# A change to a kernel

A Trainium2 kernel in Tile. Each change is traced through the code before it is run; then its result is given, and at the end why.

## The inputs

From the reference program:

~~~python
D_MODEL = 1024
BATCH = 1
SEQ = 1024
DEPTH = 1
GRID_W = 64
CTX_LEN = 256
D_FOURIER = 256
FOURIER_GROUPS = 4
D_CONV = 256
CONV_WIDTH = 31
N_NA_HEADS = 8
NA_HEAD_DIM = 64
D_NA = N_NA_HEADS * NA_HEAD_DIM
WIN_ROWS = 8
WIN_COLS = 16
QKV_START = D_FOURIER + 2 * D_CONV
KV_START = QKV_START + D_NA
D_IN = QKV_START + 3 * D_NA
D_MIX = D_FOURIER + D_CONV + D_NA
D_FF = 4 * D_MODEL
N_MOD = 6
RMS_EPS = 1e-6
LN_EPS = 1e-5
HEAD_DIM = 64
POOL_WIDTH = D_MODEL // 4
POOL_WINDOWS = (2, 4, 8, 16)
POOL_GROUPS = len(POOL_WINDOWS)
POOL_GROUP_DIM = POOL_WIDTH // POOL_GROUPS
ATTN_WIDTH = D_MODEL - POOL_WIDTH
ATTN_HEADS = ATTN_WIDTH // HEAD_DIM
DILATION_CFG = ((128, 1), (512, 4), (2048, 16))
N_DIL = len(DILATION_CFG)
HEADS_PER_DIL = ATTN_HEADS // N_DIL
ATTN_OUT_WIDTH = HEADS_PER_DIL * HEAD_DIM
IN_PROJ_WIDTH = POOL_WIDTH + 3 * ATTN_WIDTH
OUT_PROJ_WIDTH = POOL_WIDTH + ATTN_OUT_WIDTH
ROT_DIM = HEAD_DIM // 4
ROPE_THETA = 500000.0
D_FF_2 = 11 * D_MODEL // 4
def setup_inputs(seed=0):
    out = dict(first_inputs(seed))
    for name, value in second_inputs(seed + 1).items():
        if name != "x":
            out[name + "_2"] = value
    return out
def setup_inputs(seed=0):
    import zlib
    import numpy as np
    out = dict(_drawn_inputs(seed))
    spreads = {}
    factors = {'norm1_g': 2.893,
     'conv_dw_b': 8.0,
     'conv_norm_g': 4.961,
     'conv_norm_b': 23.723,
     'conv_pw_b': 8.0,
     'na_rpb': 8.0,
     'b_pool_2': 5.262,
     'conv_b_2': 8.0}
    for name, (base, spread) in spreads.items():
        noise = np.random.default_rng([zlib.crc32(name.encode()), seed]).standard_normal(out[name].shape)
        drawn = base * np.exp(spread * noise) if base else spread * noise
        out[name] = __import__('jax').numpy.asarray(drawn.astype(out[name].dtype))
    for name, factor in factors.items():
        out[name] = (out[name] * factor).astype(out[name].dtype)
    return out
~~~

## The kernel

This version passes the check below. Parts that the changes do not touch are left out, as marked.

~~~python
from contextlib import ExitStack
import numpy as np
import concourse.bass as bass
import concourse.tile as tile
from concourse import mybir
F32 = mybir.dt.float32
F32R = mybir.dt.float32r
I32 = mybir.dt.int32
AF = mybir.ActivationFunctionType
ALU = mybir.AluOpType
AX = mybir.AxisListType
PSUM = bass.MemoryType.PSUM
DRAM = bass.MemoryType.DRAM
P = 128
S = 1024
D = 1024
KT = 8
H = 512
NCTX = 256
# ... lines 20 to 37 left out
def _tw(w):
    k, m = w.shape
    return np.ascontiguousarray(
        w.reshape(k // P, P, m // P, P).transpose(2, 1, 0, 3).reshape(m // P, P, k)
    )
def _nw(w, cols):
    k, m = w.shape
    a = w.reshape(k // 256, 2, P, m // cols, cols).transpose(3, 0, 2, 1, 4)
    return np.ascontiguousarray(a.reshape(m // cols, k // 256, P, 2 * cols))
def _kw(w, kc, mc):
    k, m = w.shape
    a = w.reshape(k // (kc * P), kc, P, m // mc, mc).transpose(0, 3, 2, 1, 4)
    return np.ascontiguousarray(a.reshape(k // (kc * P), m // mc, P, kc * mc))
def shape_constants():
    n = np.arange(512, dtype=np.float64)
# ... lines 53 to 55 left out
    dft = dft.reshape(2, 2, 4, P, 512).transpose(0, 2, 3, 1, 4).reshape(2, 4, P, 1024)
    m = np.arange(64, dtype=np.float64)
    a64 = 2.0 * np.pi * np.mod(np.outer(m, m), 64) / 64.0
    blk = np.zeros((2, P, P))
    for g in range(2):
        blk[0, 64 * g:64 * g + 64, 64 * g:64 * g + 64] = np.cos(a64)
        blk[1, 64 * g:64 * g + 64, 64 * g:64 * g + 64] = np.sin(a64)
    rowm = np.full((8, 16, 2, 12), 1.0e30)
    colm = np.full((8, 16, 3, 32), 1.0e30)
    for rh in range(2):
        for b in range(8):
            r = 8 * rh + b
            r0 = min(max(r - 4, 0), 8) - 4 * rh
            rowm[b, :, rh, r0:r0 + 8] = 0.0
    for ct, (qc, kc) in enumerate([(0, 0), (16, 8), (48, 32)]):
        for i in range(16):
            c = qc + i
            c0 = min(max(c - 8, 0), 48) - kc
            colm[:, i, ct, c0:c0 + 16] = 0.0
# ... lines 75 to 92 stand in the diff
    }
def prepare(i):
    a = {k: np.asarray(v) for k, v in i.items()}
    out = dict(shape_constants())
    out["xT"] = np.ascontiguousarray(a["x"][0].T.reshape(KT, P, 2, H).transpose(2, 1, 0, 3).reshape(2, P, KT * H))
    out["pos"] = np.ascontiguousarray(a["positions_2"][0].reshape(KT, P).T)
    out["ctxT"] = np.ascontiguousarray(
        a["ctx"][0].T.reshape(KT, P, NCTX).transpose(1, 0, 2).reshape(P, KT * NCTX))
    vec = []
    for n, w in VECS:
        v = a[n]
        if n == "conv_dw_w":
            v = np.ascontiguousarray(v[0].reshape(31, 2, P).transpose(2, 1, 0)).reshape(P, 62)
        elif n == "conv_w_2":
            v = np.ascontiguousarray(v[0].reshape(3, 22, P).transpose(2, 0, 1)).reshape(P, 66)
        else:
            v = _cols(v)
        vec.append(v)
    out["vec"] = np.ascontiguousarray(np.concatenate(vec, axis=1))
    out["ada"] = _nw(a["ada_w"][0], 512)
    out["ada2"] = _nw(a["w_ada_2"][0], 512)
    out["w_in_t"] = _tw(np.ascontiguousarray(a["w_in"][0][:, :1792]))
    out["w_in_v"] = _nw(np.ascontiguousarray(a["w_in"][0][:, 1792:]), 512)
    out["w_fourier"] = np.ascontiguousarray(a["w_fourier"][0].reshape(2, P, 256))
    out["conv_pw"] = _tw(a["conv_pw_w"][0])
    r = np.zeros((8, RPB_HEAD), a["na_rpb"].dtype)
    rv = np.zeros((8, 15, 32), a["na_rpb"].dtype)
    rv[:, :, :31] = a["na_rpb"][0]
    r[:, RPB_PAD:RPB_PAD + 480] = rv.reshape(8, 480)
# ... lines 122 to 127 left out
    qkv = np.ascontiguousarray(w[:, 256:]).reshape(D, 3, 3, 256).transpose(0, 2, 1, 3).reshape(D, 9 * 256)
    out["w_qkv2"] = _kw(np.ascontiguousarray(qkv), 4, 256)
    wp = np.zeros((2, P, P), a["w_pool_2"].dtype)
# ... lines 131 to 138 left out
def body(tc, A, stop=99, dbg=None):
    with ExitStack() as es:
        _body(tc, tc.nc, A, es, stop, dbg or {})
def _body(tc, nc, A, es, stop, dbg):
    def pool(name, bufs=1, space=None, side=None, st=None):
        kw = {}
        if space is not None:
            kw["space"] = space
        if side is not None:
            kw["side"] = side
        if space is not DRAM:
            kw["reuse_waits"] = "tile"
        return (st or es).enter_context(tc.tile_pool(name=name, bufs=bufs, **kw))
    E = {}
    def mmt():
        return E["mm"].tile([P, H], F32, tag="mm", name="mm")
    def auxt():
        return E["aux"].tile([P, H], F32, tag=E["auxtag"], name="aux")
    def banks(st, n_mm, n_aux):
        E["mm"] = pool("psmm", bufs=n_mm, space=PSUM, st=st)
        E["aux"] = pool("psaux", bufs=n_aux, space=PSUM, st=st) if n_aux else E["mm"]
        E["auxtag"] = "aux" if n_aux else "mm"
    dma = nc.sync.dma_start
# ... lines 162 to 164 left out
    pl = nc.gpsimd
    mm = nc.tensor.matmul
    def f(t):
        return t.bitcast(F32)
    def flat(t):
        n = len(t.shape) - 1
        names = " ".join("abcde"[:n])
        return t.rearrange(f"p {names} -> p ({names})") if n > 1 else t
    dram = pool("dram", space=DRAM)
    const = pool("const")
    acts = pool("acts")
    tmp = pool("tmp", bufs=2)
# ... lines 177 to 179 left out
    def V(name):
        o, w = VOFF[name]
        return vec[:, o:o + w]
    AH = acts.tile([P, KT, S], F32R, name="AH")
    AL = acts.tile([P, KT, S], F32R, name="AL")
    def atile(k, h):
        return AH[:, k, h * H:(h + 1) * H], AL[:, k, h * H:(h + 1) * H]
    def half(h, ks=range(KT)):
        return [atile(k, h) for k in ks]
    cst = const.tile([P, NC], F32, name="cst")
    ident = cst[:, 0:P]
# ... lines 191 to 196 left out
    col_d = const.tile([P, 1], F32, name="col_d")
# ... lines 198 to 200 left out
    mod2 = const.tile([P, 48], F32, name="mod2")
# ... lines 202 to 205 left out
        pl.tensor_scalar(out=h, in0=r, scalar1=1.0, scalar2=0.0, op0=ALU.mult, op1=ALU.add)
        E["lo"].tensor_tensor(out=l, in0=r, in1=f(h), op=ALU.subtract)
    E["lo"] = pl
    class Weights:
        def __init__(self, st, bufs_raw=3, bufs=4):
            self.raw = pool("wraw", bufs=bufs_raw, st=st)
            self.sp = pool("wsp", bufs=bufs, st=st)
        def load(self, src, width=1024):
            r = self.raw.tile([P, width], F32, tag="wr", name="wr")
            dma(r, src)
            h = self.sp.tile([P, width], F32R, tag="wh", name="wh")
            l = self.sp.tile([P, width], F32R, tag="wl", name="wl")
            split(h, l, r)
            return h, l
    W = Weights(es, 2, 4)
    def mm3(ps, wh, wl, xh, xl, start, stop_):
        mm(ps, wh, xh, start=start, stop=False)
        mm(ps, wh, xl, start=False, stop=False)
        E["last"] = mm(ps, wl, xh, start=False, stop=stop_)
    def mods_acc(src, g, v, wpool, apool=None):
        accs = [(apool or stg).tile([P, H], F32, tag=z, name="macc", bufs=2) for z in ("kh", "kl")]
# ... lines 227 to 236 left out
        pl.tensor_tensor(out=accs[0], in0=accs[0], in1=accs[1], op=ALU.add)
# ... lines 238 to 245 left out
    def mods_two(g, wpool):
# ... lines 247 to 253 left out
        row = tmp.tile([P, H], F32, tag="t2", name="mrow", bufs=3)
        act(row[0:2, :], ps[0:2, :], AF.Copy)
        pt = auxt()
# ... lines 257 to 259 left out
        for v, dst in enumerate((mod, modc)):
            dve.tensor_tensor(out=dst[:, 4 * g:4 * g + 4], in0=pv_[:, v], in1=V("ada_b")[:, 4 * g:4 * g + 4],
                              op=ALU.add)
    def rstd_core(v, nb):
        q = tmp.tile([P, 2, 4], F32, tag="rq", name="rq")
        y, t = q[:, 0, :nb], q[:, 1, :nb]
        act(t, v, AF.Sqrt)
        dve.reciprocal(out=y, in_=t)
        dve.scalar_tensor_tensor(out=t, in0=v, scalar=-0.5, in1=y, op0=ALU.mult, op1=ALU.mult)
        dve.tensor_tensor(out=t, in0=t, in1=y, op=ALU.mult)
        dve.scalar_tensor_tensor(out=y, in0=t, scalar=1.5, in1=y, op0=ALU.add, op1=ALU.mult)
        return y
    def spread(y, nb, w):
        dg = tmp.tile([P, H], F32, tag="t2", name="dg", bufs=3)
        for b in range(nb):
            dve.tensor_scalar(out=dg[:, b * P:(b + 1) * P], in0=ident, scalar1=y[:, b:b + 1], scalar2=None,
                              op0=ALU.mult)
        pr = auxt()[:, :w]
        i_ = mm(pr, ones, dg[:, :w], start=True, stop=True)
        return pr, i_
    def colsum(accs, col, w, eps):
        nb = w // P
# ... lines 282 to 288 left out
    def rstd_of(accs, col, eps, w=H):
        v, nb, _ = colsum(accs, col, w, eps)
        return spread(rstd_core(v, nb), nb, w)[0]
    class SumSq:
        def __init__(self, w=H, tag="nacc", pool_=None, engs=(0,)):
            self.accs = {e: (pool_ or tmp).tile([P, H], F32, tag=f"{tag}{e}", name=tag)[:, :w] for e in engs}
            self.seen = set()
            self.n = 0
            self.w = w
            self.engs = engs
        def add(self, x, scale=None):
            kw = {} if scale is None else {"scale": scale}
            e = self.engs[self.n % len(self.engs)]
            acc = self.accs[e]
            if e not in self.seen:
                act(acc, x, AF.Square, **kw)
                self.seen.add(e)
            else:
                sq = tmp.tile([P, H], F32, tag="t2", name="nsq", bufs=3)[:, :self.w]
                act(sq, x, AF.Square, **kw)
                (dve, pl)[e].tensor_tensor(out=acc, in0=acc, in1=sq, op=ALU.add)
            self.n += 1
        def all(self):
            return list(self.accs.values())
    def modnorm(x, r, a, sh, hi, lo, w=H):
        u = tmp.tile([P, H], F32, tag="t2", name="nu", bufs=3)[:, :w]
        dve.scalar_tensor_tensor(out=u, in0=x, scalar=a, in1=r, op0=ALU.mult, op1=ALU.mult)
        act(hi, u, AF.Identity, bias=sh)
        dve.scalar_tensor_tensor(out=lo, in0=u, scalar=sh, in1=f(hi), op0=ALU.add, op1=ALU.subtract)
    def scales(dst, m_, o, g):
        for k in range(KT):
            dve.scalar_tensor_tensor(out=dst[:, k:k + 1], in0=m_[:, o + k:o + k + 1], scalar=1.0,
                                     in1=g[:, k:k + 1], op0=ALU.add, op1=ALU.mult)
    def dbg_act(name, ks=range(KT), fix=None):
        if name in dbg:
            for h in range(2):
                for k in ks:
                    hi, lo = atile(k, h)
                    t = tmp.tile([P, H], F32, name="dt", tag="t2", bufs=3)
                    if fix and fix(k):
                        a_, b_ = fix(k)
# ... lines 330 to 345 left out
    XS = dram.tile([KT, P, S], F32, name="XS")
    a1 = const.tile([P, 2, KT], F32, name="a1")
    def proj_t(wh, wl, xt, nk=KT, n=H):
        p_ = mmt()[:, :n]
# ... lines 350 to 355 left out
    with ExitStack() as sa:
# ... lines 357 to 369 left out
        with ExitStack() as sx:
# ... lines 371 to 373 left out
            def norm1(h):
# ... lines 375 to 378 left out
                ss = SumSq(engs=(0, 1))
# ... lines 380 to 388 left out
            for q in range(2):
                for g in (2 + q, q):
                    mods_two(g, aw)
                ks = range(4 * q, 4 * q + 4)
# ... lines 393 to 418 left out
        def q_proj(pr, ps=None):
            wq = W.load(A["w_in_t"][6 + pr])
            for h in range(2):
                p_ = ps.tile([P, H], F32, tag="fill", name="fill") if ps else mmt()
# ... lines 423 to 439 left out
            u0 = tmp.tile([P, H], F32, tag="t2", name="u0", bufs=3)
# ... lines 441 to 443 left out
                us = tmp.tile([P, H], F32, tag="t2", name="us", bufs=3)
# ... lines 445 to 453 left out
        with ExitStack() as sx:
            cx = pool("cxp", side="right", st=sx).tile([P, KT, NCTX], F32, name="cx")
            dma(flat(cx), A["ctxT"])
            ss = SumSq(NCTX, engs=(0, 1))
# ... lines 458 to 510 left out
        for ct in range(2):
# ... lines 512 to 517 left out
        def conv_tail():
# ... lines 519 to 535 left out
            for h in range(2):
                v_, nb, i_ = colsum([vp[:, ct, hs[h]] for ct in range(2)], col_c, H, 1.0e-5)
# ... lines 538 to 560 left out
        for _ in q_proj(0):
# ... lines 562 to 576 left out
        for _ in tail:
# ... lines 578 to 583 left out
        with ExitStack() as sb:
# ... lines 585 to 587 left out
            obank = psm.tile([P, H], F32, name="obank", bufs=1)
# ... lines 589 to 598 left out
            def load_head(hd):
                pr, e = divmod(hd, 2)
                rows = slice(64 * e, 64 * e + 64)
                qs = b2.tile([P, 8, P], F32R, tag="qs", name="qs")
                ks = b2.tile([P, 16, 64], F32R, tag="ks", name="ks")
# ... lines 604 to 619 left out
            live = {}
            den = {}
            def qk(n):
                hd, t = divmod(n, 8)
                rh, c = divmod(t, 4)
                qs, ks, kl, kcs, kcl, vw, vx = heads[hd]
                c0 = (0, 8, 24, 32)[c]
                r0 = 4 * rh
                s_ = psm.tile([P, 1024], F32, tag="s", name="s", bufs=3)
                cb, sl_ = s_[:, 256:512], s_[:, 512:896]
# ... lines 630 to 636 left out
                st_ = b2.tile([P, 1], F32, tag="st", name="st", bufs=4)
# ... lines 638 to 642 left out
            def tr(n):
                s_, p_, vw, vx = live[n]
                tp = s_[:, 256:896].rearrange("p (a b) -> p a b", a=5)
                pt = b2.tile([P, 5, P], F32, tag="pt", name="pt")
# ... lines 647 to 651 left out
            def pv(n):
# ... lines 653 to 655 left out
                pt, vw, vx = live.pop(n)
                o_ = obank[:, c * 64:c * 64 + 64]
# ... lines 658 to 667 left out
            def emit_o(pr, rh):
                kh, kl = hilo()
                for j in range(2):
                    tp = obank[:, 256:512]
# ... lines 672 to 683 left out
            fill = fillers()
# ... lines 685 to 759 left out
    if "mix" in dbg:
        for h in range(2):
            for k in range(KT):
                hi, lo = atile(k, h)
# ... lines 764 to 766 left out
                t2 = tmp.tile([P, H], F32, name="dt", tag="t2", bufs=3)
# ... lines 768 to 774 left out
    def group(wt_pairs, acts_, nk, n=H):
        p_ = mmt()[:, :n]
# ... lines 777 to 783 left out
    def rope_tables(rp):
        pi_ = rp.tile([P, KT], I32, name="posi")
        dma(pi_, A["pos"])
# ... lines 787 to 789 left out
        a_ = rp.tile([P, KT, 8], F32, name="ang")
        for t in range(KT):
            dve.tensor_scalar(out=a_[:, t], in0=invf, scalar1=pf[:, t:t + 1], scalar2=None, op0=ALU.mult)
        c_, parts = 2.0 * np.pi, []
        for _ in range(4):
            e_ = np.floor(np.log2(c_)) - 11
            q_ = np.floor(c_ / 2.0 ** e_) * 2.0 ** e_
            parts.append(float(q_))
# ... lines 798 to 802 left out
        for i in range(3):
            dve.tensor_scalar(out=k_, in0=a_, scalar1=float(1.0 / (2.0 * np.pi)), scalar2=None, op0=ALU.mult)
            if i < 2:
                dve.tensor_copy(out=ki, in_=k_)
                dve.tensor_copy(out=k_, in_=ki)
            else:
                dve.tensor_scalar(out=k_, in0=k_, scalar1=12582912.0, scalar2=None, op0=ALU.add)
                dve.tensor_scalar(out=k_, in0=k_, scalar1=-12582912.0, scalar2=None, op0=ALU.add)
            dve.tensor_copy(out=kr, in_=k_)
            dve.tensor_tensor(out=kl, in0=k_, in1=f(kr), op=ALU.subtract)
            for p_ in parts:
                for z in (f(kr), kl):
                    dve.scalar_tensor_tensor(out=a_, in0=z, scalar=-p_, in1=a_, op0=ALU.mult, op1=ALU.add)
        dve.tensor_scalar(out=a_, in0=a_, scalar1=3.1415925, scalar2=-3.1415925, op0=ALU.min, op1=ALU.max)
        act(sin, a_, AF.Sin)
        dve.scalar_tensor_tensor(out=k_, in0=a_, scalar=-1.0, in1=a_, op0=ALU.mult, op1=ALU.max)
# ... lines 819 to 825 stand in the diff
        for h in range(2):
            dma(flat(X[:, h]), A["xT"][h])
        with ExitStack() as sb:
            banks(sb, 6, 2)
            ct_ = pool("ctmp", st=sb)
            with ExitStack() as sr:
                rope_tables(pool("rope", side="right", st=sr))
            hh = pool("hh", bufs=9, st=sb)
            def norm2(h, ss):
                r = rstd_of(ss.all(), col_d, 1.0e-6)
                for k in range(KT):
                    modnorm(X[:, h, k], r, a2[:, 0, k:k + 1], mod[:, 24 + k:25 + k], *atile(k, h))
            sums = [SumSq(), SumSq()]
            order = (2, 3, 4, 5, 6, 7, 0, 1)
            for mp in range(4):
                ws = [W.load(A["w_out"][2 * mp + j]) for j in range(2)]
                mods(A["ada"], 6 + mp, 0, mod, V("ada_b"), W.raw)
                if mp == 3:
                    scales(a2[:, 0], mod, 32, V("norm2_g"))
                for h in range(2):
                    for j in range(2):
                        m = 2 * mp + j
                        tc_ = tcols(ws[j], KT)
                        p_ = group([tc_[k] for k in order],
                                   [[mview(k, z) for z in atile(k, h)] for k in order], KT)
                        dve.scalar_tensor_tensor(out=X[:, h, m], in0=p_, scalar=mod[:, 16 + m:17 + m],
                                                 in1=X[:, h, m], op0=ALU.mult, op1=ALU.add)
                        sums[h].add(X[:, h, m])
                    if mp == 3:
                        norm2(h, sums[h])
            if "x1" in dbg:
                for h in range(2):
                    for k in range(KT):
                        dma(dbg["x1"][k * P:(k + 1) * P, h * H:(h + 1) * H], X[:, h, k])
# ... lines 860 to 862 left out
            def up1(ms):
                ws = [W.load(A["w1"][m]) for m in ms]
                for h in range(2):
                    for m, w in zip(ms, ws):
                        p_ = group(tcols(w, KT), half(h), KT)
                        r = tmp.tile([P, H], F32, tag="t2", name="r", bufs=3)
                        act(r, p_, AF.Relu)
                        s = ct_.tile([P, H], F32, tag="hs", name="hs")
                        pl.tensor_tensor(out=s, in0=r, in1=r, op=ALU.mult)
                        a_ = hh.tile([P, H], F32R, tag="hh", name="hh")
                        b_ = hh.tile([P, H], F32R, tag="hl", name="hl")
                        act(a_, r, AF.Square)
                        dve.tensor_tensor(out=b_, in0=s, in1=f(a_), op=ALU.subtract)
                        hid[m, h] = (a_, b_)
            def down1(c, last):
                ws = []
                for mp in range(4):
                    ws.append(W.load(A["w2"][c, mp]))
                    if not last:
                        for h in range(2):
                            down_m(c, mp, ws[mp], h)
                if last:
                    for h in range(2):
                        for mp in range(4):
                            down_m(c, mp, ws[mp], h)
                        finish1(h)
            def down_m(c, mp, w, h):
                for j in range(2):
                    m = 2 * mp + j
                    p_ = group([(w[0][:, k * 256 + j * P:k * 256 + (j + 1) * P],
                                 w[1][:, k * 256 + j * P:k * 256 + (j + 1) * P]) for k in range(4)],
                               [hid[4 * c + k, h] for k in range(4)], 4)
                    dve.scalar_tensor_tensor(out=X[:, h, m], in0=p_, scalar=mod[:, 40 + m:41 + m],
                                             in1=X[:, h, m], op0=ALU.mult, op1=ALU.add)
                    if c == 7:
                        fsum[h][0].add(X[:, h, m])
                        fsum[h][1].add(X[:, h, m], scale=V("final_norm_g")[:, m:m + 1])
            fsum = [[SumSq(), SumSq(tag=f"nacc2{h}", pool_=ct_, engs=(1,))] for h in range(2)]
# ... lines 901 to 918 stand in the diff
            for g in (10, 11):
                mods(A["ada"], g, 0, mod, V("ada_b"), W.raw)
            for c in range(8):
                if c < 7:
                    up1((4 * c + 4,))
                if c < 6:
                    mods(A["ada2"], 2 * c, 2, mod2, V("b_ada_2"), W.raw)
                if c == 2:
                    scales(a2[:, 1], mod2, 8, V("g_pre_mix_2"))
                    dve.tensor_tensor(out=a2[:, 1], in0=a2[:, 1], in1=V("final_norm_g"), op=ALU.mult)
                down1(c, c == 7)
                if c < 7:
                    up1((4 * c + 5,))
                    if c < 6:
                        mods(A["ada2"], 2 * c + 1, 2, mod2, V("b_ada_2"), W.raw)
                    up1((4 * c + 6, 4 * c + 7))
    dbg_act("h2")
# ... lines 936 to 947 stand in the diff
            if g == 1:
                b, r = divmod(t, 4)
                return slice(512 * b + r, 512 * b + r + 4 * 127 + 1, 4)
            return slice(t, t + 8 * 127 + 1, 8)
        def keys(g, t):
            if g == 0 and t > 0:
                return slice((t - 1) * P, (t + 1) * P), 2
# ... lines 955 to 988 stand in the diff
                    xh, xl = AH[:, k, sl], AL[:, k, sl]
                    wh, wl = (z[:, (k % 4) * 256:(k % 4 + 1) * 256] for z in wq[w_][k // 4])
                    mm(p_, xh, wh, start=(k == 0), stop=False)
                    mm(p_, xh, wl, start=False, stop=False)
                    mm(p_, xl, wh, start=False, stop=(k == KT - 1))
                if len(pend) > 1 or (pend and w_ == 2):
                    trans()
                if w_ == 2:
# ... lines 997 to 1020 stand in the diff
                outs[g, t] = d2.tile([P, 4, 66], F32, tag="ot", name="ot", bufs=4)
            ot = outs[g, t]
# ... lines 1023 to 1085 stand in the diff
                dve.tensor_tensor(out=s_[:, g:g + 1], in0=q[:, 1 + g:2 + g], in1=d_[g], op=ALU.mult)
# ... lines 1087 to 1105 stand in the diff
            for j in range(2):
                nc.tensor.transpose(tp[:, j * P:(j + 1) * P], flat(acc)[:, j * P:(j + 1) * P], ident)
            src = tp[:, 0:256].rearrange("p (a b) -> p a b", a=2)
# ... lines 1109 to 1129 stand in the diff
            full, top = slice(0, P), slice(64, P)
            B, C = bc[:, 0], bc[:, 1]
            for ct in range(2):
                dbl(B, u[:, ct], 1, full)
                if ct == 0:
                    dbl(C, B, 2, top)
                else:
                    dbl(C, B, 2, full)
# ... lines 1138 to 1218 stand in the diff
    with ExitStack() as sf:
        banks(sf, 6, 2)
        yp = pool("yp", st=sf)
        Y = yp.tile([P, 2, KT, H], F32, name="Y3")
        gp = pool("gp", bufs=2, st=sf)
        hp = pool("hp", bufs=6, st=sf)
        cw = V("conv_w_2")
        cb = V("conv_b_2")
        hid = {}
        def up2(js):
            ws = [(W.load(A["w_up"][j]), W.load(A["w_up"][22 + j])) for j in js]
            Gs = []
            for j in js:
                G = gp.tile([P, 2 + S], F32, tag="G", name="G")
                pl.memset(G[:, 0:2], 0.0)
                Gs.append(G)
            for h in range(2):
                for j, (wg, wv), G in zip(js, ws, Gs):
                    p_ = group(tcols(wg, KT), half(h), KT)
                    act(G[:, 2 + h * H:2 + (h + 1) * H], p_, AF.Copy)
                    C = gp.tile([P, H], F32, tag="C", name="C", bufs=2)
                    act(C, p_, AF.Identity, scale=cw[:, 44 + j:45 + j], bias=cb[:, j:j + 1])
# ... lines 1241 to 1247 left out
                    a_ = hp.tile([P, H], F32R, tag="hh", name="hh")
                    b_ = hp.tile([P, H], F32R, tag="hl", name="hl")
                    act(a_, C, AF.Copy)
                    dve.tensor_tensor(out=b_, in0=C, in1=f(a_), op=ALU.subtract)
                    hid[j, h] = (a_, b_)
        def down_m(c, w, m, h):
            o_ = (m % 4) * P
# ... lines 1255 to 1276 left out
        def down2(c):
            ws = [W.load(A["w_down"][c, q]) for q in range(2)]
# ... lines 1279 to 1298 left out
def kernel(**inputs):
# ... lines 1300 to 1302 left out
    arrays, A = {}, {}
    for name, a in prepare(inputs).items():
        arrays[f"in_{name}_dram"] = a
        A[name] = nc.dram_tensor(f"in_{name}_dram", a.shape, mybir.dt.from_np(a.dtype), kind="ExternalInput").ap()
    A["out"] = nc.dram_tensor("out_0_dram", OUT, F32, kind="ExternalOutput").ap()
# ... lines 1308 to 1311 left out
~~~

## The check

Each version is built for the chip and then run in the instruction-level simulator with its race detector on. The run must end, and the outputs must be finite and agree with the reference within bounds. A version can fail by a data race, a semaphore race, a deadlock, NaN or inf, wrong values, a read of memory that it has not written, or a refusal by the build. The simulator fills memory that was never written with NaN and refuses most reads of bytes that still belong to an earlier tile. Tile gives a tile its slot at its first write; tiles of one tag take their slots in the order in which the code first writes them, while other ready work may be reordered; a deadlock over slots is found when the kernel is built. The race detector takes semaphore waits and drains, with what follows from them, as order. Queue order serves between TensorE's matmuls and transposes, except in the row-tile case below; on another engine it does not order a compute instruction's write after an earlier compute instruction's read, whatever the distance. It also counts as data races, when nothing orders them, two engines on one PSUM bank and 32-partition quadrant, reads included; two matmuls from different row tiles of one tiling mode into one bank and quadrant; and two Pool instructions in which different Q7 cores both read or both write the same 16 partitions, the cores being counted from each operand's start partition. A wait on an engine's compute instruction covers its earlier compute instructions. Most reads of SBUF or PSUM bytes last written under another tensor's name are refused, padding included.

## Change 1, to the kernel above

~~~diff
--- before.py
+++ after.py
@@ -75,18 +75,18 @@
     i = np.arange(P)[:, None]
     j = np.arange(2 * P)[None, :]
     dist = P + i - j
-    m2a = np.where((dist >= 0) & (dist <= P), 0.0, -1.0e30)
+    m2a = np.where((dist >= 0) & (dist <= P), 0.0, 1.0e30)
     d2 = i - j[:, :P]
-    m2b = np.where((d2 >= 0) & (d2 % 2 == 0), 0.0, -1.0e30)
-    t = np.arange(S, dtype=np.float64)
-    rc = np.zeros((2, P, S))
+    m2b = np.where((d2 >= 0) & (d2 % 2 == 0), 0.0, 1.0e30)
+    t = np.arange(16, dtype=np.float64)
+    rc = np.zeros((2, P, 16))
     for g, w in enumerate((2, 4, 8, 16)):
         rc[g // 2, 64 * (g % 2):64 * (g % 2) + 64] = 1.0 / np.minimum(t + 1.0, float(w))
     invf = np.float32(500000.0) ** (-np.arange(0, 16, 2, dtype=np.float32) / np.float32(16))
     cst = np.concatenate([np.eye(P), blk[0], blk[1], m2a, m2b, np.tile(invf, (P, 1))], axis=1)
     return {
         "dft": np.ascontiguousarray(dft, dtype=np.float32),
-        "rcnt": np.ascontiguousarray(rc.transpose(1, 0, 2).reshape(P, 2 * S), dtype=np.float32),
+        "rcnt": np.ascontiguousarray(rc.transpose(1, 0, 2).reshape(P, 32), dtype=np.float32),
         "cst": np.ascontiguousarray(cst, dtype=np.float32),
         "rowm": np.ascontiguousarray(rowm.reshape(P, 24)[::-1], dtype=np.float32),
         "colm": np.ascontiguousarray(colm.reshape(P, 96)[::-1], dtype=np.float32),
@@ -819,7 +819,6 @@
         dve.tensor_scalar(out=k_, in0=k_, scalar1=-1.0, scalar2=float(np.pi / 2), op0=ALU.mult, op1=ALU.add)
         act(cos, k_, AF.Sin)
     a2 = const.tile([P, 2, KT], F32, name="a2")
-    R1 = const.tile([P, 2, 4], F32, name="R1")
     with ExitStack() as sx:
         xp = pool("xp", st=sx)
         X = xp.tile([P, 2, KT, H], F32, name="X")
@@ -901,18 +900,21 @@
             def finish1(h):
                 v1, nb, _ = colsum(fsum[h][0].all(), col_d, H, 1.0e-6)
                 v2, _, _ = colsum(fsum[h][1].all(), col_d, H, 0.0)
-                y1 = rstd_core(v1, nb)
+                y1 = tmp.tile([P, 4], F32, tag="ry", name="ry")
+                dve.tensor_copy(out=y1, in_=rstd_core(v1, nb))
                 t = tmp.tile([P, 4], F32, tag="rt", name="rt")
-                dve.tensor_copy(out=R1[:, h], in_=y1)
                 dve.tensor_tensor(out=t, in0=v2, in1=y1, op=ALU.mult)
                 dve.tensor_tensor(out=t, in0=t, in1=y1, op=ALU.mult)
                 dve.tensor_scalar(out=t, in0=t, scalar1=1.0e-6, scalar2=None, op0=ALU.add)
                 y2 = rstd_core(t, nb)
-                dve.tensor_tensor(out=t, in0=y2, in1=R1[:, h], op=ALU.mult)
+                dve.tensor_tensor(out=t, in0=y2, in1=y1, op=ALU.mult)
                 r = spread(t, nb, H)[0]
                 for k in range(KT):
                     modnorm(X[:, h, k], r, a2[:, 1, k:k + 1], mod2[:, k:k + 1], *atile(k, h))
+                r = spread(y1, nb, H)[0]
                 for k in range(KT):
+                    dve.scalar_tensor_tensor(out=X[:, h, k], in0=X[:, h, k], scalar=V("final_norm_g")[:, k:k + 1],
+                                             in1=r, op0=ALU.mult, op1=ALU.mult)
                     dma(XS[k, :, h * H:(h + 1) * H], X[:, h, k])
             up1((0, 1))
             up1((2, 3))
@@ -936,12 +938,20 @@
     if stop <= 6:
         return
     OG = dram.tile([2, S, 264], F32, name="OG")
+    a3 = const.tile([P, 3, KT], F32, name="a3")
     with ExitStack() as sd:
-        banks(sd, 3, 0)
-        psd = pool("psd", bufs=2, space=PSUM, st=sd)
-        qkv = pool("qkv", bufs=2, st=sd)
+        qkv = pool("qkv", st=sd)
         d2 = pool("d2", bufs=2, st=sd)
+        ps_ = sd.enter_context(ExitStack())
+        banks(ps_, 3, 0)
+        psd = pool("psd", bufs=3, space=PSUM, st=ps_)
         T = {}
+        buf = {1: 0, 2: 1, 0: 0}
+        for j in range(2):
+            for nm in "qk":
+                T[nm, j] = None
+        def big(nm, shape, name):
+            return qkv.tile(shape, F32, tag=nm, name=name)
         def tok(g, t):
             if g == 0:
                 return slice(t * P, (t + 1) * P)
@@ -955,34 +965,28 @@
             if g == 1 and t > 3:
                 return slice(t - 4, t - 4 + 4 * 255 + 1, 4), 2
             return tok(g, t), 1
-        def proj2(g, first=False):
+        pend = []
+        def trans():
+            g, w_, t, nat = pend.pop(0)
+            dst = T[g, "qkv"[w_]]
+            tp = mmt()
+            for j in range(2):
+                nc.tensor.transpose(tp[:, j * P:(j + 1) * P], flat(nat)[:, j * P:(j + 1) * P], ident)
+            src = tp[:, 0:256].rearrange("p (a b) -> p a b", a=2)
+            if t % 2:
+                act(dst[:, :, t * P:(t + 1) * P], src, AF.Copy)
+            else:
+                dve.tensor_copy(out=dst[:, :, t * P:(t + 1) * P], in_=src)
+        def proj2(g, seq):
             wq = {}
-            def load(w_):
-                wq[w_] = [W.load(A["w_qkv2"][kc, 3 * g + w_]) for kc in range(2)]
-                nm = "qkv"[w_]
-                T[g, nm] = qkv.tile([P, 2, S] if w_ < 2 else [P, KT, 256], F32, tag=nm + "T", name=nm + "T")
-            load(0)
-            if first:
-                load(1)
-            seq = [(w_, t) for w_ in range(3) for t in range(KT)]
-            if first:
-                seq = [(w_, t) for hh_ in range(2) for w_ in range(2) for t in range(4 * hh_, 4 * hh_ + 4)]
-                seq += [(2, t) for t in range(KT)]
-            pend = []
-            def trans():
-                w_, t, nat = pend.pop(0)
-                dst = T[g, "qkv"[w_]]
-                tp = mmt()
-                for j in range(2):
-                    nc.tensor.transpose(tp[:, j * P:(j + 1) * P], flat(nat)[:, j * P:(j + 1) * P], ident)
-                src = tp[:, 0:256].rearrange("p (a b) -> p a b", a=2)
-                if t % 2:
-                    act(dst[:, :, t * P:(t + 1) * P], src, AF.Copy)
-                else:
-                    dve.tensor_copy(out=dst[:, :, t * P:(t + 1) * P], in_=src)
-            for w_, t in seq:
+            for n_, (w_, t) in enumerate(seq):
                 if w_ not in wq:
-                    load(w_)
+                    wq[w_] = [W.load(A["w_qkv2"][kc, 3 * g + w_]) for kc in range(2)]
+                    if len(wq) > 2:
+                        wq.pop(next(iter(wq)))
+                    nm = "qkv"[w_]
+                    if (g, nm) not in T:
+                        T[g, nm] = big(nm + str(buf[g]), [P, 2, S] if w_ < 2 else [P, KT, 256], nm + "T")
                 p_ = mmt()[:, :256]
                 for k in range(KT):
                     sl = tok(g, t) if w_ == 2 else slice(t * P, (t + 1) * P)
@@ -997,24 +1001,25 @@
                     act(T[g, "v"][:, t], p_, AF.Copy)
                 else:
                     nat = d2.tile([P, 4, 64], F32, tag="nat", name="nat", bufs=4)
-                    act(flat(nat), p_, AF.Copy, scale=0.125 if w_ == 0 else 1.0)
+                    act(flat(nat), p_, AF.Copy, scale=-0.125 if w_ == 0 else 1.0)
                     rt = d2.tile([P, 4, 4, 8], F32, tag="rt", name="rt")
                     cb = cos[:, t:t + 1, :].to_broadcast([P, 4, 8])
                     sb_ = sin[:, t:t + 1, :].to_broadcast([P, 4, 8])
                     t1, t2 = nat[:, :, 0:8], nat[:, :, 8:16]
-                    e_ = pl
-                    e_.tensor_tensor(out=rt[:, 0], in0=t1, in1=cb, op=ALU.mult)
-                    e_.tensor_tensor(out=rt[:, 1], in0=t2, in1=sb_, op=ALU.mult)
-                    e_.tensor_tensor(out=rt[:, 2], in0=t2, in1=cb, op=ALU.mult)
-                    e_.tensor_tensor(out=rt[:, 3], in0=t1, in1=sb_, op=ALU.mult)
-                    e_.tensor_tensor(out=t1, in0=rt[:, 0], in1=rt[:, 1], op=ALU.subtract)
-                    e_.tensor_tensor(out=t2, in0=rt[:, 2], in1=rt[:, 3], op=ALU.add)
-                    pend.append((w_, t, nat))
+                    pl.tensor_tensor(out=rt[:, 0], in0=t1, in1=cb, op=ALU.mult)
+                    pl.tensor_tensor(out=rt[:, 1], in0=t2, in1=sb_, op=ALU.mult)
+                    pl.tensor_tensor(out=rt[:, 2], in0=t2, in1=cb, op=ALU.mult)
+                    pl.tensor_tensor(out=rt[:, 3], in0=t1, in1=sb_, op=ALU.mult)
+                    pl.tensor_tensor(out=t1, in0=rt[:, 0], in1=rt[:, 1], op=ALU.subtract)
+                    pl.tensor_tensor(out=t2, in0=rt[:, 2], in1=rt[:, 3], op=ALU.add)
+                    pend.append((g, w_, t, nat))
+                if n_ == len(seq) - 1:
+                    while pend:
+                        trans()
                 yield
-            while pend:
-                trans()
         live = {}
         outs = {}
+        accs = {}
         def qk2(n):
             g, t, j = n
             if j == 0:
@@ -1023,63 +1028,65 @@
             rows = slice(64 * (j % 2), 64 * (j % 2) + 64)
             ksl, nk = keys(g, t)
             w = nk * P
-            s_ = psd.tile([P, 256], F32, tag="s", name="s")[:, :w]
-            mm(s_, T[g, "q"][rows, j // 2, tok(g, t)], T[g, "k"][rows, j // 2, ksl], start=True, stop=True)
+            s_ = psd.tile([P, 2, 256], F32, tag="s", name="s")
+            mm(s_[:, 0, :w], T[g, "q"][rows, j // 2, tok(g, t)], T[g, "k"][rows, j // 2, ksl], start=True, stop=True)
             mask = cst[:, 640:768] if g == 2 else cst[:, 640 - w:640]
-            ss_ = d2.tile([P, 256], F32, tag="ss", name="ss")[:, :w]
-            dve.tensor_tensor_reduce(out=ss_, in0=s_, in1=mask, scale=1.0, scalar=-3.0e38,
-                                     op0=ALU.add, op1=ALU.max, accum_out=ot[:, j, 65:66])
-            nm_ = d2.tile([P, 1], F32, tag="nm", name="nm", bufs=4)
-            dve.tensor_scalar(out=nm_, in0=ot[:, j, 65:66], scalar1=-1.0, scalar2=None, op0=ALU.mult)
-            p_ = d2.tile([P, 256], F32, tag="p", name="p")[:, :w]
-            act(p_, ss_, AF.Exp, bias=nm_, accum_out=ot[:, j, 64:65])
-            live[n] = (p_, nk)
+            p_ = d2.tile([P, 256], F32, tag="p", name="p", bufs=3)[:, :w]
+            dve.tensor_tensor_reduce(out=p_, in0=s_[:, 0, :w], in1=mask, scale=1.0, scalar=3.0e38,
+                                     op0=ALU.add, op1=ALU.min, accum_out=ot[:, j, 65:66])
+            act(p_, p_, AF.Exp, bias=ot[:, j, 65:66], scale=-1.0, accum_out=ot[:, j, 64:65])
+            live[n] = (s_, p_, nk)
         def tr2(n):
             g, t, j = n
-            p_, nk = live[n]
-            tp = psd.tile([P, 2, P], F32, tag="t", name="t")
+            s_, p_, nk = live[n]
+            w = nk * P
             pt = d2.tile([P, 2, P], F32, tag="pt", name="pt")
             for i in range(nk):
-                nc.tensor.transpose(tp[:, i], p_[:, i * P:(i + 1) * P], ident)
+                nc.tensor.transpose(s_[:, 1, i * P:(i + 1) * P], p_[:, i * P:(i + 1) * P], ident)
             if j % 2:
-                act(pt[:, :nk], tp[:, :nk], AF.Copy)
+                act(flat(pt)[:, :w], s_[:, 1, :w], AF.Copy)
             else:
-                dve.tensor_copy(out=pt[:, :nk], in_=tp[:, :nk])
+                dve.tensor_copy(out=flat(pt)[:, :w], in_=s_[:, 1, :w])
             live[n] = (pt, nk)
-        obank = psd.tile([P, 2, 4, 64], F32, name="obank", bufs=1)
+        obs = {}
         def pv2(n):
             g, t, j = n
             pt, nk = live.pop(n)
-            o_ = obank[:, t % 2]
+            if j == 0:
+                if g == 0:
+                    og = []
+                    for i in (1, 2):
+                        z = d2.tile([P, 4, 66], F32, tag=f"og{i}", name="og")
+                        dma(flat(z), OG[i - 1, t * P:(t + 1) * P, :])
+                        og.append(z)
+                    outs["m", t] = og
+                obs[g, t] = psd.tile([P, 4, 64], F32, tag="o", name="o", bufs=2)
+            o_ = obs[g, t]
             for i in range(nk):
                 vt = t if i == nk - 1 else (t - 1 if g == 0 else t - 4)
                 mm(o_[:, j], pt[:, i], T[g, "v"][:, vt, 64 * j:64 * j + 64], start=(i == 0), stop=(i == nk - 1))
             if j == 3:
-                ot = outs[g, t]
+                obs.pop((g, t))
+                ot = outs.pop((g, t))
                 act(ot[:, :, 0:64], o_, AF.Copy)
                 if g > 0:
-                    outs.pop((g, t))
                     sl = tok(g, t)
                     st_ = sl.step or 1
                     dma(bass.AP(tensor=OG.tensor, offset=OG.offset + ((g - 1) * S + sl.start) * 264,
                                 ap=[[st_ * 264, P], [1, 264]]), ot.rearrange("p a b -> p (a b)"))
                 else:
-                    merge(t)
-        def merge(t):
-            o0 = outs.pop((0, t))
-            og = [o0]
-            for g in (1, 2):
-                o_ = d2.tile([P, 4, 66], F32, tag=f"og{g}", name="og")
-                dma(flat(o_), OG[g - 1, t * P:(t + 1) * P, :])
-                og.append(o_)
+                    merge(t, ot)
+        def merge(t, ot):
+            og = [ot] + outs.pop(("m", t))
+            e_ = dve if t % 4 == 3 else pl
             q = d2.tile([P, 6, 4], F32, tag="mg", name="mg")
             M = q[:, 0:1]
             m_ = [o_[:, :, 65:66].rearrange("p a b -> p b a") for o_ in og]
             d_ = [o_[:, :, 64:65].rearrange("p a b -> p b a") for o_ in og]
-            dve.tensor_tensor(out=M, in0=m_[0], in1=m_[1], op=ALU.max)
-            dve.tensor_tensor(out=M, in0=M, in1=m_[2], op=ALU.max)
+            dve.tensor_tensor(out=M, in0=m_[0], in1=m_[1], op=ALU.min)
+            dve.tensor_tensor(out=M, in0=M, in1=m_[2], op=ALU.min)
             for g in range(3):
-                dve.tensor_tensor(out=q[:, 1 + g:2 + g], in0=m_[g], in1=M, op=ALU.subtract)
+                dve.tensor_tensor(out=q[:, 1 + g:2 + g], in0=M, in1=m_[g], op=ALU.subtract)
             act(flat(q[:, 1:4]), flat(q[:, 1:4]), AF.Exp)
             s_ = d2.tile([P, 3, 4], F32, tag="mg2", name="mg2")
             for g in range(3):
@@ -1087,19 +1094,15 @@
             dve.tensor_tensor(out=q[:, 4:5], in0=s_[:, 0:1], in1=s_[:, 1:2], op=ALU.add)
             dve.tensor_tensor(out=q[:, 4:5], in0=q[:, 4:5], in1=s_[:, 2:3], op=ALU.add)
             dve.reciprocal(out=q[:, 5:6], in_=q[:, 4:5])
+            acc = d2.tile([P, 4, 64], F32, tag="macc2", name="macc2", bufs=3)
             for g in range(3):
                 dve.tensor_tensor(out=q[:, 1 + g:2 + g], in0=q[:, 1 + g:2 + g], in1=q[:, 5:6], op=ALU.mult)
-            acc = d2.tile([P, 4, 64], F32, tag="macc2", name="macc2")
-            for j in range(4):
-                for g in range(3):
-                    w_ = q[:, 1 + g, j:j + 1]
-                    if g == 0:
-                        dve.tensor_scalar(out=acc[:, j], in0=og[g][:, j, 0:64], scalar1=w_, scalar2=None, op0=ALU.mult)
-                    else:
-                        dve.scalar_tensor_tensor(out=acc[:, j], in0=og[g][:, j, 0:64], scalar=w_, in1=acc[:, j],
-                                                 op0=ALU.mult, op1=ALU.add)
+                wb = q[:, 1 + g].to_broadcast([P, 4, 64])
+                z = acc if g == 0 else og[g][:, :, 0:64]
+                e_.tensor_tensor(out=z, in0=og[g][:, :, 0:64], in1=wb, op=ALU.mult)
+                if g:
+                    e_.tensor_tensor(out=acc, in0=acc, in1=z, op=ALU.add)
             accs[t] = acc
-        accs = {}
         def merge_out(t):
             acc = accs.pop(t)
             tp = mmt()
@@ -1109,21 +1112,20 @@
             act(AH[:, 2:4, t * P:(t + 1) * P], src, AF.Copy)
             dve.tensor_tensor(out=AL[:, 2:4, t * P:(t + 1) * P], in0=src, in1=f(AH[:, 2:4, t * P:(t + 1) * P]),
                               op=ALU.subtract)
-        def pool_branch():
-            u = qkv.tile([P, 2, S], F32, tag="qT", name="up")
+        PB = {}
+        def pool_u():
+            u = PB["u"] = big("q1", [P, 2, S], "up")
             for ct in range(2):
                 w = W.load(A["w_u2"][ct])
                 for h in range(2):
                     p_ = group(tcols(w, KT), half(h), KT)
                     act(u[:, ct, h * H:(h + 1) * H], p_, AF.Copy)
                     yield
-            bc = qkv.tile([P, 2, S], F32, tag="kT", name="bc")
-            rc = qkv.tile([P, 2, S], F32, tag="vT", name="rc")
+        def pool_mix():
+            u = PB["u"]
+            bc = PB["bc"] = big("k1", [P, 2, 2, S // 2], "bc").rearrange("p a b c -> p a (b c)")
+            rc = d2.tile([P, 2, 16], F32, tag="rc", name="rc", bufs=1)
             dma(flat(rc), A["rcnt"])
-            wp = d2.tile([P, 256], F32, tag="wp", name="wp", bufs=1)
-            dma(wp, A["w_pool"])
-            bs = d2.tile([P, 2], F32, tag="bs", name="bs", bufs=1)
-            dve.tensor_tensor(out=bs, in0=V("b_pool_2"), in1=V("pool_scale_2"), op=ALU.mult)
             def dbl(dst, src, w, rows):
                 pl.tensor_tensor(out=dst[rows, w:S], in0=src[rows, w:S], in1=src[rows, 0:S - w], op=ALU.add)
                 act(dst[rows, 0:w], src[rows, 0:w], AF.Copy)
@@ -1138,81 +1140,121 @@
                     dbl(B, C, 4, full)
                     dbl(C, B, 8, top)
                 for z, rows in ((B, slice(0, 64)), (C, top)):
-                    dve.tensor_tensor(out=B[rows], in0=z[rows], in1=rc[rows, ct], op=ALU.mult)
-                dve.tensor_tensor(out=B, in0=B, in1=u[:, ct], op=ALU.subtract)
-                for h in range(2):
+                    dve.tensor_tensor(out=B[rows, 0:16], in0=z[rows, 0:16], in1=rc[rows, ct], op=ALU.mult)
+                    dve.scalar_tensor_tensor(out=u[rows, ct, 16:S], in0=z[rows, 16:S], scalar=rc[rows, ct, 15:16],
+                                             in1=u[rows, ct, 16:S], op0=ALU.mult, op1=ALU.subtract)
+                dve.tensor_tensor(out=u[:, ct, 0:16], in0=B[:, 0:16], in1=u[:, ct, 0:16], op=ALU.subtract)
+        def pool_out():
+            u = PB["u"]
+            wp = d2.tile([P, 256], F32, tag="wp", name="wp", bufs=1)
+            dma(wp, A["w_pool"])
+            bs = d2.tile([P, 2], F32, tag="bs", name="bs", bufs=1)
+            dve.tensor_tensor(out=bs, in0=V("b_pool_2"), in1=V("pool_scale_2"), op=ALU.mult)
+            for h in range(2):
+                for ct in range(2):
                     p_ = mmt()
-                    mm(p_, wp[:, ct * P:(ct + 1) * P], B[:, h * H:(h + 1) * H], start=True, stop=True)
+                    mm(p_, wp[:, ct * P:(ct + 1) * P], u[:, ct, h * H:(h + 1) * H], start=True, stop=True)
                     y = tmp.tile([P, H], F32, tag="t2", name="yp", bufs=3)
                     act(y, p_, AF.Identity, scale=V("pool_scale_2")[:, ct:ct + 1], bias=bs[:, ct:ct + 1])
                     hi, lo = atile(ct, h)
                     split(hi, lo, y)
                     yield
-        for _ in proj2(2, True):
-            pass
-        for g in (2, 1, 0):
-            fill = proj2(g - 1) if g > 0 else pool_branch()
-            seq = [(g, t, j) for t in range(KT) for j in range(4)]
-            for i in range(len(seq) + 2):
-                if i < len(seq):
-                    qk2(seq[i])
-                if i % 4 != 3 and (g > 0 or i % 3 == 0):
-                    next(fill, None)
-                if 0 <= i - 1 < len(seq):
-                    tr2(seq[i - 1])
-                if i >= 2:
-                    pv2(seq[i - 2])
-            for _ in fill:
-                pass
-        for t in range(KT):
-            merge_out(t)
-    for nm, ks in (("pool", (0, 1)), ("attn2", (2, 3))):
-        if nm in dbg:
-            for h in range(2):
-                for i, k in enumerate(ks):
-                    hi, lo = atile(k, h)
-                    t = tmp.tile([P, H], F32, name="dt", tag="t2", bufs=3)
-                    dve.tensor_tensor(out=t, in0=f(hi), in1=f(lo), op=ALU.add)
-                    dma(dbg[nm][i * P:(i + 1) * P, h * H:(h + 1) * H], t)
-    if stop <= 7:
-        return
-    a3 = const.tile([P, 3, KT], F32, name="a3")
-    with ExitStack() as sy:
-        banks(sy, 6, 2)
-        xp = pool("xp2", st=sy)
-        X = xp.tile([P, 2, KT, H], F32, name="X2")
-        Y = xp.tile([P, 2, KT, H], F32, name="Y2")
-        scales(a3[:, 0], mod2, 32, V("g_pre_ffn_2"))
-        dve.tensor_tensor(out=a3[:, 1], in0=mod2[:, 16:24], in1=V("g_post_mix_2"), op=ALU.mult)
-        dve.tensor_tensor(out=a3[:, 2], in0=mod2[:, 40:48], in1=V("g_post_ffn_2"), op=ALU.mult)
-        for h in range(2):
-            for k in range(KT):
-                dma(X[:, h, k], XS[k, :, h * H:(h + 1) * H])
-            r = spread(R1[:, h], 4, H)[0]
-            for k in range(KT):
-                dve.scalar_tensor_tensor(out=X[:, h, k], in0=X[:, h, k], scalar=V("final_norm_g")[:, k:k + 1], in1=r,
-                                         op0=ALU.mult, op1=ALU.mult)
-        ws = [W.load(A["w_out2"][0, mp]) for mp in range(4)]
-        for h in range(2):
-            ss = SumSq(tag="dacc", pool_=xp, engs=(0, 1))
+        Y = {}
+        ssq = {}
+        def w_out2(h):
+            if h == 0:
+                PB["w"] = [W.load(A["w_out2"][0, mp]) for mp in range(4)]
+            ws = PB["w"]
+            tags = (("v1", "q1"), ("q0", "k0"))[h]
+            Y[h] = [big(tg, [P, 4, H], "Y2") for tg in tags]
+            ss = ssq[h] = SumSq(engs=(0, 1))
             for m in range(KT):
                 w = ws[m // 2]
                 o_ = (m % 2) * P
                 p_ = group([(w[0][:, k * 256 + o_:k * 256 + o_ + P], w[1][:, k * 256 + o_:k * 256 + o_ + P])
                             for k in range(4)], half(h, range(4)), 4)
-                act(Y[:, h, m], p_, AF.Copy)
-                ss.add(Y[:, h, m])
-            r = rstd_of(ss.all(), col_d, 1.0e-6)
-            s2 = SumSq(tag="dacc", pool_=xp, engs=(0, 1))
+                y = Y[h][m // 4][:, m % 4]
+                act(y, p_, AF.Copy)
+                ss.add(y)
+                yield
+        def run(it):
+            for _ in it:
+                pass
+        def chain(*its):
+            for it in its:
+                yield from it
+        lo4, hi4 = range(4), range(4, 8)
+        h0 = [(w_, t) for w_ in range(3) for t in lo4]
+        h1 = [(w_, t) for w_ in (2, 1, 0) for t in hi4]
+        run(proj2(1, h0))
+        def merges(ts):
+            for t in ts:
+                merge_out(t)
+            yield
+        def mix_now():
+            pool_mix()
+            yield
+        seq = [(g, t, j) for g in (1, 2, 0) for t in range(KT) for j in range(4)]
+        full = [(w_, t) for w_ in range(3) for t in range(KT)]
+        plan = [
+            (0, 16, 12, proj2(1, h1)),
+            (16, 32, 24, proj2(2, full)),
+            (32, 64, 12, proj2(0, h0)),
+            (64, 80, 17, chain(pool_u(), mix_now(), proj2(0, h1))),
+            (82, 99, 13, chain(pool_out(), merges(lo4), w_out2(0))),
+        ]
+        for i in range(len(seq) + 2):
+            if i < len(seq):
+                qk2(seq[i])
+            if 0 <= i - 1 < len(seq):
+                tr2(seq[i - 1])
+            for a_, b_, n_, it in plan:
+                if a_ <= i < b_:
+                    for _ in range((i - a_ + 1) * n_ // (b_ - a_) - (i - a_) * n_ // (b_ - a_)):
+                        next(it, None)
+                    if i == b_ - 1:
+                        run(it)
+            if i >= 2:
+                pv2(seq[i - 2])
+        run(plan[-1][3])
+        for t in hi4:
+            merge_out(t)
+        for nm, ks in (("pool", (0, 1)), ("attn2", (2, 3))):
+            if nm in dbg:
+                for h in range(2):
+                    for i, k in enumerate(ks):
+                        hi, lo = atile(k, h)
+                        t = tmp.tile([P, H], F32, name="dt", tag="t2", bufs=3)
+                        dve.tensor_tensor(out=t, in0=f(hi), in1=f(lo), op=ALU.add)
+                        dma(dbg[nm][i * P:(i + 1) * P, h * H:(h + 1) * H], t)
+        if stop <= 7:
+            return
+        ps_.close()
+        banks(sd, 6, 2)
+        scales(a3[:, 0], mod2, 32, V("g_pre_ffn_2"))
+        dve.tensor_tensor(out=a3[:, 1], in0=mod2[:, 16:24], in1=V("g_post_mix_2"), op=ALU.mult)
+        dve.tensor_tensor(out=a3[:, 2], in0=mod2[:, 40:48], in1=V("g_post_ffn_2"), op=ALU.mult)
+        xst = big("k1", [P, 4, H], "xst")
+        def post(h):
+            for k in range(4):
+                dma(xst[:, k], XS[k, :, h * H:(h + 1) * H])
+            r = rstd_of(ssq[h].all(), col_d, 1.0e-6)
+            s2 = SumSq(engs=(0, 1))
+            ys = [Y[h][k // 4][:, k % 4] for k in range(KT)]
             for k in range(KT):
-                dve.scalar_tensor_tensor(out=Y[:, h, k], in0=Y[:, h, k], scalar=a3[:, 1, k:k + 1], in1=r,
-                                         op0=ALU.mult, op1=ALU.mult)
-                (dve if k % 2 else pl).tensor_tensor(out=X[:, h, k], in0=X[:, h, k], in1=Y[:, h, k], op=ALU.add)
-                s2.add(X[:, h, k])
-                dma(XS[k, :, h * H:(h + 1) * H], X[:, h, k])
+                y = ys[k]
+                dve.scalar_tensor_tensor(out=y, in0=y, scalar=a3[:, 1, k:k + 1], in1=r, op0=ALU.mult, op1=ALU.mult)
+                (dve if k % 2 else pl).tensor_tensor(out=y, in0=y, in1=xst[:, k % 4], op=ALU.add)
+                if k < 4:
+                    dma(xst[:, k], XS[k + 4, :, h * H:(h + 1) * H])
+                s2.add(y)
+                dma(XS[k, :, h * H:(h + 1) * H], y)
             r = rstd_of(s2.all(), col_d, 1.0e-6)
             for k in range(KT):
-                modnorm(X[:, h, k], r, a3[:, 0, k:k + 1], mod2[:, 24 + k:25 + k], *atile(k, h))
+                modnorm(ys[k], r, a3[:, 0, k:k + 1], mod2[:, 24 + k:25 + k], *atile(k, h))
+        post(0)
+        run(w_out2(1))
+        post(1)
     dbg_act("h3")
     if stop <= 8:
         return
~~~

### Trace

1. The diff in order:
 - Constants: `m2a`/`m2b` fill becomes +1e30; `rcnt` shrinks to [128, 32].
 - `R1` goes; `finish1` copies `y1` into tag `ry`, scales X by `final_norm_g` and a second `spread`, then stores to `XS`.
 - `qkv` has one buffer with tags q0, k0, v0, q1, k1, v1; PSUM becomes mm×3, s×3, o×2.
 - `proj2` takes a sequence, with `pend`/`trans` shared; q is scaled by -0.125.
 - `qk2`/`tr2` share one `s` tile [P,2,256]; max becomes min; `og` loads move into `pv2`.
 - `merge` uses broadcast multiplies on Pool or Vector; `macc2` has 3 buffers.
 - The pool branch is split into `pool_u`, `pool_mix`, `pool_out`; `w_out2` and `post` replace the `sy` block; a `plan` interleaves the pool parts and `w_out2(0)` with the loop.

2. Signs. The score is now the negated logit. `op0=ALU.add` with +1e30 and `op1=ALU.min` from 3.0e38 gives m' = -max. `act(p_, p_, AF.Exp, bias=ot[:, j, 65:66], scale=-1.0` computes exp(logit - max), which is 0 for masked keys. In `merge`, M is the min of m', and M - m'_g = max_g - max_all. Mask slices: cst 384:640 for `m2a`, 640:768 for `m2b`; g=0, t=0 uses 512:640, the diagonal half. The algebra holds.

3. PSUM count. `s` is 2×256×4 = 2048 bytes, one bank, ×3; `o` pads to a bank, ×2; mm ×3. The total is 8 banks. `tr2` writes half 1 of the bank after the reduce has read half 0, because `p_` feeds the transposes. A first-matmul flag clears bits, not data (the Trainium skill's PSUM page), and nothing accumulates in half 0. The odd-j score matmul uses rows 64-127, but a slot is reused only after its copy to `pt`. No two engines meet unordered in a bank here.

4. Does a new q0/k0/v0 tile displace one still to be read? g=1 is indices 0..31, g=2 32..63, g=0 64..95. `proj2(0, h0)` has 12 units over 32 trips from i=32; the first runs at i=34 (3·12//32 = 1). The last q0/k0 read of g=1 is `qk2` at i=31; the last v0 read is `pv2` at i=33. For g=2, 24 units run over i=16..31 and `run(it)` finishes before `qk2(seq[32])`. All old readers precede the new writers.

5. Is half of a tile read before it is written? h0 fills t=0..3. For g=1, t<4, `tok` gives 512·0+r step 4, tokens 0..511, which are natural tiles 0..3. t=4 comes at i=16; `proj2(1, h1)` ends at i=15. For g=0, t=4 comes at i=80; the chain of 4+1+12 = 17 units ends at i=79. At the last unit `while pend: trans()` flushes before the yield, so no transposed tile is left behind.

6. Tags q1/k1/v1 after g=2: `u` takes q1 at i=64, last read by `qk2` at i=63; `bc` takes k1 in `mix_now`; v1 is read until `pv2` at i=65. `w_out2(0)` takes v1 and q1 only after `pool_out`'s matmuls have read `u`; `xst` takes k1 after `bc`; `w_out2(1)` takes q0 and k0 after the loop. Each tile is 2048 floats, 8 KiB. Six tags ×1 equals the old three ×2, 48 KiB. In `d2`, `ss` frees 2 KiB, while `p` and `macc2` take 1 KiB each.

7. AH/AL. `pool_out` (from i=82) overwrites k=0,1 and `merge_out` k=2,3. Their older readers, `pool_u` and `proj2(0, h1)`, are all emitted by i=79. `w_out2(0)` reads `half(0, range(4))`: tokens 0..511, supplied by `pool_out` and `merges(lo4)`. `post(0)` writes only half 0; `w_out2(1)` reads half 1.

8. Can `macc2` deadlock? `merge(t)` comes at i = 69+4t. `merges(lo4)` is unit 5 of 13 over 17 trips, reached at i=88. By then t=0..4 want five tiles in three slots, so `merge(3)` waits for `merge_out(0)`, emitted later. `merge_out(0)` needs `acc[0]` and an mm bank after four `pool_out` groups; none of these needs `merge(3)`. The blocked `ot` ring (t=7 needs t=3) and `og` ring (t=5 needs t=3) feed only later merges. Other ready work may pass the blocked write. At the end `merge(7)` waits for `merge_out(4)`, which comes after the eight `w_out2(0)` groups; these need only t=0..3. No cycle closes. The removed code likewise filled two slots with eight accumulators before any `merge_out`, a larger backlog.

9. DRAM. `og` for t=0 is loaded in `pv2(64)`, i=66, after the last g=2 store at i=65; Tile tracks the `OG` accesses. In `post`, `dma(xst[:, k], XS[k + 4, ...])` follows the add that read `xst[:, k]`, and the store `XS[k]` carries `y`, which depends on the earlier load. The order follows data.

10. Pool mix. For ct=1, B ends as window 8 and C's top as window 16. Columns 0..15 use `rc[rows, ct]`; columns 16 up use `rc[rows, ct, 15:16]` = 1/w, right since w ≤ 16. `u[rows, ct, 16:S]` becomes mean minus u; the first 16 follow from B. C's rows 0-63 are unwritten for ct=0 and never read. `bc` is rearranged to [P,2,1024], which fits its indices.

11. `finish1`: `y1` has its own tile, so the second `rstd_core` cannot displace it. Two `spread` results fit the two aux banks. The X scaling is traced after `modnorm` has read X, so the plain x reaches the norm and the scaled one `XS`, matching the removed reload.

12. Weights. `wq` keeps two entries, four of the four split slots, and the third load waits only on finished matmuls. `PB["w"]` holds all four until `w_out2(1)`, with no other `W.load` between. `nacc0`/`nacc1` have two buffers and alternate `ssq[0]`, `s2`, `ssq[1]`, `s2`, each freed by `colsum` before it is wanted again.

13. Operands. `merge`'s Pool work touches SBUF only. `wb = q[:, 1 + g].to_broadcast([P, 4, 64])` starts from a [P, 4] view, so it needs a trailing dimension added; the rope use starts from equal rank. The Trainium skill does not say how the builder treats this. If the dimension is appended, each head gets its weight; otherwise the build would probably object. This stays the open point.

14. Weighing. Slot lifetimes, half-filled tiles, signs and PSUM banks all close on printed lines. The riskiest new access is `acc` of `merge(3)` waiting on a later `merge_out(0)`; it closes because `merge_out(0)` needs only `acc[0]` and earlier mm tiles. The rank of the broadcast leaves a residual build risk. The forecast is a pass.

Verdict before the run: it passes the check (chance of passing: 74 in 100).

### Result

The version passed the check.

## Why change 1 passed

A near version produced NaN or inf:

~~~text
NonfiniteError: OG_10032 has 4224 nan elements, 12.5%
~~~

From that version to this one:

~~~diff
--- before.py
+++ after.py
@@ -1025,11 +1025,4 @@
             if j == 0:
                 outs[g, t] = d2.tile([P, 4, 66], F32, tag="ot", name="ot", bufs=4)
-                if g == 0:
-                    og = []
-                    for i in (1, 2):
-                        o_ = d2.tile([P, 4, 66], F32, tag=f"og{i}", name="og")
-                        dma(flat(o_), OG[i - 1, t * P:(t + 1) * P, :])
-                        og.append(o_)
-                    outs["m", t] = og
             ot = outs[g, t]
             rows = slice(64 * (j % 2), 64 * (j % 2) + 64)
@@ -1061,4 +1054,11 @@
             pt, nk = live.pop(n)
             if j == 0:
+                if g == 0:
+                    og = []
+                    for i in (1, 2):
+                        z = d2.tile([P, 4, 66], F32, tag=f"og{i}", name="og")
+                        dma(flat(z), OG[i - 1, t * P:(t + 1) * P, :])
+                        og.append(z)
+                    outs["m", t] = og
                 obs[g, t] = psd.tile([P, 4, 64], F32, tag="o", name="o", bufs=2)
             o_ = obs[g, t]
~~~

The place most easily broken is the first read of `OG` by group 0. In `seq`, index 63 is (2, 7, 3) and index 64 is (0, 0, 0). Each trip calls `qk2(seq[i])` first and `pv2(seq[i - 2])` last. The last group-2 store is therefore written at i=65, in `pv2` under `if j == 3:`. This version puts `dma(flat(z), OG[i - 1, t * P:(t + 1) * P, :])` in `pv2` under `if j == 0:`, so for t=0 it is written at i=66, after that store, and Tile can order the read after the write.

The near version put the same load in `qk2`, at i=64, one trip before the store. Tile's dependencies follow program order, so the load had no earlier write of those rows to wait for. Group 2 tile 7 owns tokens `slice(t, t + 8 * 127 + 1, 8)`: 7, 15, ..., 127 of the first 128, which is 16 rows. 16 × 264 = 4224, and 4224 / (128 × 264) = 12.5%, exactly the message. The rule comes from the code's order; the message shows the unwritten rows.

Before the change, `merge(t)` did the load inside `pv2` at `j == 3`, after a whole separate loop for group 2.

On a chip. No chip run of this version is shown, and a pass in the simulator leaves that open.

The trace in hindsight. Step 9 decided it: load at i=66, last group-2 store at i=65, both recounted as right. Step 14 nevertheless ranked the `macc2` wait as the riskiest access; the near run points to the `OG` order.

Step 7 is false in "`pool_out` (from i=82)": 1·13//17 = 0 at i=82, so the first unit runs at i=83. Its conclusion stands.

Step 13 rested on a guess about `to_broadcast` from a [P, 4] view; the pass settles that the build accepts it and the values agree. The pass also settles step 8's slot doubt for the build.

To carry over. When a software-pipelined loop crosses from producers to a consumer of a DRAM scratch, compare the trip of the first load with that of the last store, counting each stage's lag: a load written earlier in program order has no store to wait for.
